# A change to a kernel

A Trainium2 kernel in raw Bass. Each change is traced through the code before it is run; then its result is given, and at the end why.

## The inputs

From the reference program:

~~~python
D_MODEL = 1024
BATCH = 1
SEQ = 256
DEPTH = 2
POOL_WINDOWS = (2, 4, 8, 16)
POOL_WIDTH = 512
POOL_GROUP = POOL_WIDTH // len(POOL_WINDOWS)
N_HEADS = 8
HEAD_DIM = 64
ATTN_WIDTH = N_HEADS * HEAD_DIM
MOBA_BLOCK = 256
MOBA_TOP_K = 3
Q_CHUNK = 64
ROPE_THETA = 10000.0
N_BRANCH = 2
IN_WIDTH = POOL_WIDTH + 3 * ATTN_WIDTH + N_BRANCH * D_MODEL
D_FF = 2816
EPS = 1e-6
NEG = -1e30
GDN_HEADS = 4
GDN_DK = 128
GDN_DV = 128
GDN_CONV = 4
GDN_CHUNK = 64
RET_HEADS = 4
RET_DK = 64
RET_DV = 128
RET_CHUNK = 64
DIL_HEADS = 4
DIL_DH = 128
DIL_PATTERNS = ((128, 1), (512, 4), (2048, 16))
DIFF_HEADS = 4
DIFF_DK = 64
DIFF_DV = 128
Q_BLOCK = 128
GDN_QK_W = GDN_HEADS * GDN_DK
GDN_V_W = GDN_HEADS * GDN_DV
GDN_CONV_W = 2 * GDN_QK_W + GDN_V_W
RET_QK_W = RET_HEADS * RET_DK
RET_V_W = RET_HEADS * RET_DV
IN0_SPLITS = (GDN_CONV_W, GDN_V_W, GDN_HEADS, GDN_HEADS, RET_QK_W, RET_QK_W, RET_V_W, RET_V_W)
IN0_W = sum(IN0_SPLITS)
MIX0_W = GDN_V_W + RET_V_W
def setup_inputs(seed=0):
    out = dict(first_inputs(seed))
    for name, value in second_inputs(seed + 1).items():
        if name != "x":
            out[name + "_2"] = value
    return out
def setup_inputs(seed=0):
    import zlib
    import numpy as np
    out = dict(_drawn_inputs(seed))
    spreads = {}
    factors = {'q_norm': 3.072,
     'k_norm': 2.902,
     'l0_ffn1_norm_2': 6.898,
     'l0_mix_norm_2': 3.474,
     'l0_gdn_norm_2': 8.0,
     'l0_ffn2_norm_2': 8.0,
     'l1_ffn1_norm_2': 8.0,
     'l1_mix_norm_2': 15.443,
     'l1_lambda_q1_2': 3.592,
     'l1_lambda_k1_2': 7.087,
     'l1_lambda_k2_2': 8.0,
     'l1_diff_norm_2': 200.0,
     'l1_ffn2_norm_2': 31.612,
     'final_norm_2': 24.286}
    for name, (base, spread) in spreads.items():
        noise = np.random.default_rng([zlib.crc32(name.encode()), seed]).standard_normal(out[name].shape)
        drawn = base * np.exp(spread * noise) if base else spread * noise
        out[name] = jnp.asarray(drawn.astype(out[name].dtype))
    for name, factor in factors.items():
        out[name] = (out[name] * factor).astype(out[name].dtype)
    return out
~~~

## The kernel

This version passes the check below. Parts that the changes do not touch are left out, as marked.

~~~python
from contextlib import ExitStack
import math
from concourse import mybir
F32 = mybir.dt.float32
F32R = mybir.dt.float32r
ALU = mybir.AluOpType
ACT = mybir.ActivationFunctionType
AX_X = mybir.AxisListType.X
P = 128
SEQ = 256
TT = SEQ // P
D = 1024
KT = D // P
# ... lines 14 to 20 stand in the diff
NEG = -1e30
PIECE = 2048
SLOTS = 3
FIRST_ORDER = (0, 2, 1, 3)
def starts(program, per_phase):
    out = [0]
    for kind in program:
# ... lines 28 to 34 stand in the diff
BT_SPLITS = {"ffn": 0, "pool_attn": 3, "delta_ret": 4, "dil_diff": 4}
TURNS = {"ffn": 1, "pool_attn": 2, "delta_ret": 1, "dil_diff": 1}
PRODUCTS = {"ffn": 1, "pool_attn": 3, "delta_ret": 1, "dil_diff": 1}
CHUNKS = {"ffn": 0, "pool_attn": 8, "delta_ret": 4, "dil_diff": 6}
ACT_EVACS = {"ffn": 0, "pool_attn": 8, "delta_ret": 8, "dil_diff": 12}
MAPS = {"ffn": 0, "pool_attn": 8, "delta_ret": 0, "dil_diff": 12}
ROUNDS = {"ffn": 0, "pool_attn": 2, "delta_ret": 0, "dil_diff": 6}
HEAD_NORMS = {"ffn": 0, "pool_attn": 2, "delta_ret": 4, "dil_diff": 4}
PROGRAM = ["ffn", "pool_attn", "ffn"] * 2 + ["ffn", "delta_ret", "ffn", "ffn", "dil_diff", "ffn"]
# ... lines 44 to 46 left out
def build(nc, program, t):
# ... lines 48 to 60 left out
    with ExitStack() as ctx:
# ... lines 62 to 65 left out
        bank = [ctx.enter_context(nc.psum_tensor(f"bank{i}", [P, 512], F32)) for i in range(8)]
# ... lines 67 to 70 left out
        xn = sb("xn", [P, TT, D])
        gain = sb("gain", [P, (len(program) + 1) * KT])
        ident = sb("ident", [P, P])
# ... lines 74 to 77 left out
        gate = sb("gate", [P, TT, CH])
# ... lines 79 to 83 left out
        mix = sb("mix", [P, MIX_FLOATS])
# ... lines 85 to 151 left out
        ot_done = sem("attention_transposed")
        gates_ready = sem("gates_ready")
        branch_ready = sem("branch_gated")
        M = {name: sem("delta_" + name) for name in (
# ... lines 156 to 162 stand in the diff
        ba_hi = sb("ba_hi", [P, KT * 8], F32R)
        ba_lo = sb("ba_lo", [P, KT * 8], F32R)
        lam_sums = sem("lambda_sums")
        lam_exp = sem("lambda_exponentials")
# ... lines 167 to 192 left out
        def retention_probs(h):
            buf = G["pr"] if h < 2 else G["decay_oa"]
# ... lines 195 to 197 left out
        A = carve(dict(probs=768, probs_t=768, u=1024, q=1024, k=1024, v=1024, sq=1024, rot=1024, qt=1024,
                       kt=1024, gates=4096, pool_w=512, pool_scale=4, qk_norm=128, pool_mean=1536,
                       mask=384, rope=256, rope_g=512, qa=1024, qb=1024))
        B = carve(dict(probs=768, probs_t=768, cq=1024, ck=1024, cv=1024, dq=1024, dk=1024, dv=1024, rot=1024, rot_q=1024,
                       cqt=1024, ckt=1024, qa=1024, qb=1024, dkt=1024, diff=1024, sq=1024, prod=256,
# ... lines 203 to 217 stand in the diff
        v_new = hid[:, :, :].rearrange("p t c -> p (t c)").rearrange("p (h e) -> p h e", h=4)
        A_PARAMS = ("pool_w", "pool_scale", "qk_norm", "pool_mean", "mask", "rope")
        tok = lambda v, d=512: v.rearrange("p (t d) -> p t d", t=TT)
        heads = lambda v, w=64: v.rearrange("p (t h d) -> p t h d", t=TT, d=w)
        def causal_map(q_t, k_t, off, width):
            return [(q_t[off:off + width, 0:P], k_t[off:off + width, 0:P]),
                    (q_t[off:off + width, P:SEQ], k_t[off:off + width, 0:SEQ])]
        @block.sync
        def _(sp):
            def load_x(j):
                tt, cols = j // 2, slice((j % 2) * 512, (j % 2 + 1) * 512)
                sp.dma_start(x[:, tt, cols], t["x"][tt * P:(tt + 1) * P, cols]).then_inc(x_in[j], 16)
# ... lines 230 to 245 left out
            for tt in range(TT):
                sp.wait_ge(xn_ready, TT * normed0[-1] + tt + 1)
                sp.dma_start(t["out"][tt * P:(tt + 1) * P, :], xn[:, tt, :]).then_inc(stored, 16)
            sp.wait_ge(stored, 16 * TT)
        @block.gpsimd
        def _(pool):
# ... lines 252 to 260 left out
            def load_pool_attn(i):
# ... lines 262 to 264 left out
                for tt in range(TT):
                    pool.dma_start(tok(A["gates"])[:, tt, :], t["a_b_gate"][i].to_broadcast([P, 2048])).then_inc(params_in, 16)
            def rotate_cq(k):
# ... lines 268 to 276 left out
                nc.gpsimd.tensor_tensor(q, q, rot, ALU.add).then_inc(cq_ready, 1)
# ... lines 278 to 281 left out
            def load_delta_ret():
                for name in G_PARAMS:
# ... lines 284 to 286 left out
                    pool.dma_start(c[:, :, 0:3], t["g_zeros"].rearrange("p (c q) -> p c q", c=4)).then_inc(params_in, 16)
            def delta_ret(k):
                h0 = head_norm0[k]
                per_head = lambda v: v.rearrange("p (n w) -> p n w", w=P)
# ... lines 291 to 297 stand in the diff
                    nc.gpsimd.tensor_tensor(lev.rearrange("p t h q -> p (t h) q"), at_m.rearrange("p t h q -> p (t h) q"),
                                            m, ALU.mult).then_inc(M["level_masked"], 1)
                head_rstd(h0 + 1, 8)
                pool.wait_ge(act_evac, evac0[k] + 8)
                gz = per_head(G["gz"])
                nc.gpsimd.tensor_tensor(gz, gz, G["gdn_norm"].unsqueeze(1).broadcast_to([P, 8, P]), ALU.mult).then_inc(M["gz_ready"], 1)
                for tt in range(TT):
                    head_rstd(h0 + 2 + tt, 4, 4 * tt)
            seen = {"pool_attn": 0, "delta_ret": 0, "dil_diff": 0}
# ... lines 307 to 342 left out
        def _(act):
# ... lines 344 to 384 left out
            def ffn(f, k):
                base = first_piece[k]
                def gates(c):
                    for tt in range(TT):
# ... lines 389 to 393 left out
                        nc.scalar.activation(gate[:, tt, :], b[:, 0:CH], ACT.Silu, scale=stat[:, 2, tt:tt + 1]).then_inc(gate_ready, 1)
# ... lines 395 to 447 left out
            def exp_map(g, i):
                act.wait_ge(max_ready, g + 1)
                pr = A["probs"][:, (g % 2) * 384:(g % 2) * 384 + 384]
# ... lines 451 to 467 left out
            def pool_attn(k, i):
# ... lines 469 to 512 left out
            def copy_banks(b0, dst, ready):
                for b in range(2):
                    ins = nc.scalar.activation(dst[:, b * 512:(b + 1) * 512], bank[b0 + b][:, :], ACT.Copy)
                ins.then_inc(M[ready], 1)
            def delta_ret(k):
                n0 = first_piece[k]
                gates, e4, scal = G["gates"], G["e4"], G["scal"]
                head = lambda v, n: v[:, n * P:(n + 1) * P]
                def take_channels(i):
                    act.wait_ge(M["ct_scaled"], i + 1)
                    if i == 2:
                        act.wait_ge(M["qk_done"], 1)
# ... lines 525 to 545 left out
                def take_t1(l):
                    for tt in range(TT):
                        act.wait_ge(M["t1_done"], TT * (l - 1) + tt + 1)
                        nc.scalar.activation(prod1[:, tt].rearrange("p h q -> p (h q)"), bank[4 + tt][:, :], ACT.Copy).then_inc(M["t1_ready"], 1)
# ... lines 550 to 556 left out
                nc.scalar.activation(ba_hi[:, :], G["ba"], ACT.Copy).then_inc(M["ba_hi"], 1)
                act.wait_ge(rstd_ready, TT * (k + 1))
                for p in range(PIECES["delta_ret"]):
# ... lines 560 to 570 left out
                    if p == 1:
# ... lines 572 to 574 left out
                        nc.scalar.activation(gates[:, 48:56], gates[:, 40:48], ACT.Exp, scale=-1.0).then_inc(M["exps_ready"], 1)
                        act.wait_ge(M["exps_ready"], 1)
                        nc.scalar.activation(gates[:, 24:32], gates[:, 24:32], ACT.Ln, bias=1.0).then_inc(M["softplus_ready"], 1)
                    if p == 3:
                        act.wait_ge(M["gcum_copied"], 1)
                        nc.scalar.activation(e4, bank[5][:, 0:16], ACT.Exp).then_inc(M["e4_ready"], 1)
                        take_channels(0)
                    if p == 4:
                        take_tokens(0, 2, tok(G["rqk_ob"]), ACT.Copy)
                        act.wait_ge(M["diff_ready"], 1)
                        nc.scalar.activation(G["decay_oa"], G["decay_oa"], ACT.Exp).then_inc(M["decay_ready"], 1)
# ... lines 586 to 588 left out
                    if p == 6:
# ... lines 590 to 592 left out
                        for h in range(4):
                            ins = nc.scalar.activation(head(G["kd"], h), psum3(6, 4)[:, h, :], ACT.Copy, scale=scal[:, 8 + h:9 + h])
                        ins.then_inc(M["kd_ready"], 1)
                        for h in range(4):
# ... lines 597 to 604 stand in the diff
                        take_channels(2)
                        take_t1(2)
                    if p == 9:
                        act.wait_ge(M["rqk_turned"], 1)
                        copy_banks(2, G["rt"], "rqk_ready")
# ... lines 610 to 640 left out
            def dil_diff(k):
# ... lines 642 to 706 left out
            for k, kind in enumerate(program):
                if k == 0:
                    act.dma_start(ident[:, :], t["ident"]).then_inc(id_in, 16)
# ... lines 710 to 738 left out
        def _(dve):
            steps = [0]
            def link(ins):
                steps[0] += 1
                ins.then_inc(dve_step, 1)
                dve.wait_ge(dve_step, steps[0])
            def split_lo(m, s):
                if isinstance(m, int) and m == 0:
                    for q in range(4):
                        part = slice(q * 512, (q + 1) * 512)
                        dve.wait_ge(hi_done if q == 3 else first_hi, 1 if q == 3 else q + 1)
                        nc.vector.tensor_tensor(w_lo[0][:, part], w_raw[0][:, part], w_hi[0][:, part].bitcast(F32),
                                                ALU.subtract).then_inc(lo_done if q == 3 else first_lo, 1)
                    return
                if isinstance(m, int) and m == 1:
                    for h in range(2):
                        part = slice(h * 1024, (h + 1) * 1024)
                        dve.wait_ge(hi_done if h else second_hi, 2 if h else 1)
                        nc.vector.tensor_tensor(w_lo[1][:, part], w_raw[1][:, part], w_hi[1][:, part].bitcast(F32),
                                                ALU.subtract).then_inc(lo_done if h else second_lo, 1)
                    return
                dve.wait_ge(hi_done, m + 1)
                nc.vector.tensor_tensor(w_lo[s][:, :], w_raw[s][:, :], w_hi[s][:, :].bitcast(F32),
                                        ALU.subtract).then_inc(lo_done, 1)
            def mean_square(k, tt):
                dve.wait_ge(ss_done, TT * k + tt + 1)
                nc.vector.tensor_scalar(stat[:, 1, tt:tt + 1], stat[:, 0, tt:tt + 1], 1.0 / D, EPS, ALU.mult, ALU.add).then_inc(mean_ready, 1)
            def norm(k, tt):
# ... lines 767 to 772 left out
                else:
                    nc.vector.tensor_scalar(xn[:, tt, :], x[:, tt, :], rstd, None, ALU.mult).then_inc(xn_ready, 1)
            def xt_low(turn, norm=None, halves=range(4)):
                for j in halves:
# ... lines 777 to 779 left out
                    if norm is None:
                        nc.vector.tensor_tensor(xt_lo[:, 4 * g:4 * g + 4, toks], psum3(4 + j, 4),
                                                xt_hi[:, 4 * g:4 * g + 4, toks].bitcast(F32), ALU.subtract).then_inc(xt_lo_done, 1)
# ... lines 783 to 789 left out
            def ffn(f, k):
                base = first_piece[k]
                def hidden(c):
                    for tt in range(TT):
                        dve.wait_ge(gate_ready, c * TT + (TT * NCH * f + tt + 1))
                        b = bank[tt if isinstance(c, int) and c == 0 else 4 + tt]
                        nc.vector.scalar_tensor_tensor(out=hid[:, tt, :], in0=b[:, CH:2 * CH], scalar=stat[:, 2, tt:tt + 1],
                                                       in1=gate[:, tt, :], op0=ALU.mult, op1=ALU.mult).then_inc(hid_ready, 1)
# ... lines 798 to 805 left out
                def ht_low(c):
# ... lines 807 to 809 left out
                    nc.vector.tensor_tensor(hidden_parts(c)[1], src.rearrange("p (k q) -> p k q", k=2),
                                            hidden_parts(c)[0].bitcast(F32), ALU.subtract).then_inc(ht_lo_done, 1)
# ... lines 812 to 837 left out
            def add_to_x(k, o, scale, split, first_bank=0):
                for j in range(4):
                    half_done(o, j, first_piece[k] + PIECES[program[k]] - 1)
                    xs = x[:, j // 2, (j % 2) * 512:(j % 2 + 1) * 512]
                    nc.vector.scalar_tensor_tensor(out=xs, in0=bank[(j + first_bank) % 4][:, :], scalar=scale, in1=xs,
                                                   op0=ALU.mult, op1=ALU.add).then_inc(x_ready, 1)
# ... lines 844 to 862 left out
            def delta_ret(k):
                n0, e0, h0 = first_piece[k], evac0[k], head_norm0[k]
                gates = G["gates"]
                per_head = lambda v: v.rearrange("p (n w) -> p n w", w=P)
                th = lambda v: v.unsqueeze(2).broadcast_to([P, 8, P])
                flat = lambda v: v.rearrange("p t h q -> p (t h) q")
                each = lambda v: v.unsqueeze(1).broadcast_to([P, 8, P])
                beta, e4, gc, scal = gates[:, 56:64], G["e4"], G["gc"], G["scal"]
                conv = G["conv"]
                tab = G["rope"].rearrange("p (c t d) -> p c t d", c=2, t=TT)
                ret = G["ret"].rearrange("p (h q) -> p h q", h=4)
                decay = per_head(G["decay_oa"])
# ... lines 875 to 881 stand in the diff
                def convolve(i, taps=(0, 1, 2)):
                    for j in taps:
                        if j == 0:
                            dve.wait_ge(M["ct_ready"], i + 1)
                        for c in range(4):
                            w = (4 * i + c) * 4 + j
                            ins = nc.vector.scalar_tensor_tensor(out=co[i % 2][:, c, :], in0=ct[i % 2][:, c, j:j + SEQ],
                                                                 scalar=conv[:, w:w + 1], in1=co[i % 2][:, c, :],
                                                                 op0=ALU.mult, op1=ALU.add)
# ... lines 891 to 894 left out
                def key_scalars():
# ... lines 896 to 900 left out
                    link(nc.vector.tensor_tensor(scal[:, 0:8], beta, hstat[:, 1, 0:8], ALU.mult))
                    nc.vector.tensor_tensor(scal[:, 8:16], scal[:, 0:8], e4[:, 8:16], ALU.mult).then_inc(M["a_ready"], 1)
                def query_scalars():
                    dve.wait_ge(M["ssq_done"], 2)
                    dve.wait_ge(M["rs_done"], 1)
                    nc.vector.tensor_scalar(scal[:, 16:24], bank[0][:, 400:408], EPS, P * EPS, ALU.add, ALU.mult)
                def mask_by_token(out, b0):
                    for n in range(8):
# ... lines 909 to 922 stand in the diff
                    nc.vector.scalar_tensor_tensor(out=pr[:, 0:SEQ], in0=bank[h % 2][:, 0:SEQ], scalar=0.125,
                                                   in1=ret[:, h, :], op0=ALU.mult, op1=ALU.mult)
                    nc.vector.scalar_tensor_tensor(out=pr[:, SEQ:384], in0=bank[h % 2][:, SEQ:384], scalar=0.125,
                                                   in1=ret[:, h, 0:P], op0=ALU.mult, op1=ALU.mult).then_inc(M["rs_ready"], 1)
                def new_values():
                    dve.wait_ge(M["vw_done"], 1)
                    nc.vector.tensor_tensor(v_new.rearrange("p h e -> p (h e)"), tok(G["u"])[:, 1, :],
                                            bank[4][:, :], ALU.subtract).then_inc(M["vn_ready"], 1)
# ... lines 931 to 933 left out
                def output_mean(tt):
                    dve.wait_ge(hsq_done, h0 + 3 + tt)
                    cols = slice(4 * tt, 4 * tt + 4)
                    nc.vector.scalar_tensor_tensor(out=hstat[:, 1, cols], in0=hstat[:, 0, cols], scalar=1.0 / P,
                                                   in1=scal[:, 16 + 4 * tt:20 + 4 * tt], op0=ALU.mult, op1=ALU.add).then_inc(hmean_ready, 1)
# ... lines 939 to 944 left out
                        ins = nc.vector.scalar_tensor_tensor(out=G["decay_oa"][:, at], in0=psum3(6 + tt, 4)[:, h, :],
                                                             scalar=hstat[:, 2, 4 * tt + h:4 * tt + h + 1],
                                                             in1=G["gz"][:, at], op0=ALU.mult, op1=ALU.mult)
                    ins.then_inc(M["half_normed"], 1)
                dve.wait_ge(M["ba_hi"], 1)
                nc.vector.tensor_tensor(ba_lo[:, :], G["ba"], ba_hi[:, :].bitcast(F32), ALU.subtract).then_inc(M["ba_split"], 1)
                dve.wait_ge(rstd_ready, TT * (k + 1))
                for tt in range(TT):
                    ins = nc.vector.tensor_scalar(rstd_diag[:, tt * P:(tt + 1) * P], ident[:, :], stat[:, 2, tt:tt + 1], None, ALU.mult)
                ins.then_inc(M["rstd_diag"], 1)
                last = PIECES["delta_ret"] - 1
                for p in range(PIECES["delta_ret"]):
                    if p == 3:
                        scale_channels(0)
                    if p == 6:
# ... lines 960 to 965 stand in the diff
                        update(6)
                    if p not in (13, 14, last):
                        ahead(n0 + p)
                    if p == 1:
                        dve.wait_ge(M["ba_t_done"], 1)
                        nc.vector.tensor_copy(G["rt"][0:8, SEQ:2 * SEQ], bank[4][0:8, 0:SEQ]).then_inc(M["ba_t_copied"], 1)
                        dve.wait_ge(M["ba_done"], 1)
                        ba = bank[5][:, 256:272].rearrange("p (t c) -> p t c", t=TT)
                        g2 = lambda a: gates[:, a:a + 8].rearrange("p (t h) -> p t h", t=TT)
                        dt = G["alog_dt"][:, 4:8]
                        nc.vector.tensor_tensor(g2(40), ba[:, :, 0:4], stat[:, 2, :].unsqueeze(2).broadcast_to([P, TT, 4]), ALU.mult)
                        for tt in range(TT):
                            ins = nc.vector.scalar_tensor_tensor(out=gates[:, 4 * tt:4 * tt + 4], in0=ba[:, tt, 4:8],
                                                                 scalar=stat[:, 2, tt:tt + 1], in1=dt, op0=ALU.mult, op1=ALU.add)
                        link(ins)
# ... lines 981 to 987 stand in the diff
                        ea = gates[:, 32:36].unsqueeze(1).broadcast_to([P, TT, 4])
                        link(nc.vector.scalar_tensor_tensor(out=g2(0), in0=g2(8), scalar=-1.0, in1=ea, op0=ALU.mult, op1=ALU.mult))
                        link(nc.vector.tensor_scalar(gates[:, 48:56], gates[:, 48:56], 1.0, None, ALU.add))
                        nc.vector.reciprocal(beta, gates[:, 48:56]).then_inc(M["g_ready"], 1)
                        nc.vector.tensor_tensor(per_head(G["decay_oa"]), G["before"].unsqueeze(1).broadcast_to([P, 8, P]),
                                                th(gates[:, 0:8]), ALU.mult).then_inc(M["ug_ready"], 1)
                    if p == 2:
                        dve.wait_ge(M["sums_done"], 1)
                        nc.vector.tensor_copy(gc, bank[5][:, 0:8]).then_inc(M["gcum_copied"], 1)
                        dve.wait_ge(M["rstd_row_ready"], 1)
                    if p == 3:
                        dve.wait_ge(M["diff_done"], 1)
                        dve.wait_ge(M["gcum_copied"], 1)
                        for i in range(8):
                            ins = nc.vector.scalar_tensor_tensor(out=decay[:, i, :], in0=psum3(6 + i // 4, 4)[:, i % 4, :],
                                                                 scalar=gc[:, i:i + 1], in1=G["below"], op0=ALU.subtract, op1=ALU.add)
                        ins.then_inc(M["diff_ready"], 1)
                        convolve(0)
                    if p == 4:
                        dve.wait_ge(act_evac, e0 + 2)
                        rope(heads(G["rqk_ob"]), heads(G["rg"]), tab[:, 0], tab[:, 1], 64).then_inc(qk_ready, 1)
                    if p == 5:
                        key_scalars()
                        dve.wait_ge(M["at_done"], 1)
# ... lines 1012 to 1024 stand in the diff
                        qd = G["qdt"].rearrange("p (h q) -> p h q", h=4)
                        nc.vector.tensor_tensor(qd, qd, co[1][:, :, P:SEQ], ALU.mult).then_inc(M["qd_ready"], 1)
                    if p == 9:
                        update(2)
                        convolve(2, (0, 1))
                        update(3)
                    if p == 10:
                        query_scalars()
                        decay_scores(0)
                        decay_scores(1)
                        update(4)
                    if p == 11:
# ... lines 1037 to 1042 stand in the diff
                        dve.wait_ge(act_evac, e0 + 6)
                        nc.vector.tensor_tensor(G["rqk_ob"], G["rqk_ob"], G["rg"], ALU.mult).then_inc(M["half_normed"], 1)
                        first_state()
                        new_values()
# ... lines 1047 to 1058 left out
            def dil_diff(k):
# ... lines 1060 to 1065 left out
                def rotate(name, j, tables, w):
                    dve.wait_ge(act_evac, e0 + 2 * j + 2)
                    rope(heads(B[name], w), heads(B["rot"], w), tables[:, 0], tables[:, 1], w).then_inc(qk_ready, 1)
# ... lines 1069 to 1085 left out
                nc.vector.tensor_reduce(lam[:, 0:2], prods, AX_X, ALU.add).then_inc(lam_sums, 1)
# ... lines 1087 to 1090 left out
                def head_mean_square(h):
                    dve.wait_ge(hsq_done, head_norm0[k] + h + 1)
                    nc.vector.tensor_scalar(hstat[:, 1, 2 * h:2 * h + 2], hstat[:, 0, 2 * h:2 * h + 2], 1.0 / P, EPS,
                                            ALU.mult, ALU.add).then_inc(hmean_ready, 1)
# ... lines 1095 to 1155 left out
            def head_mean(c, sq, n, w, scale, eps):
                dve.wait_ge(hsq_done, c + 1)
                link(nc.vector.tensor_reduce(hstat[:, 0, 0:n], sq.rearrange("p (n w) -> p n w", w=w), AX_X, ALU.add))
                nc.vector.tensor_scalar(hstat[:, 1, 0:n], hstat[:, 0, 0:n], scale, eps, ALU.mult, ALU.add).then_inc(hmean_ready, 1)
# ... lines 1160 to 1162 left out
            def rope(x, rot, cos, sin, w):
# ... lines 1164 to 1169 left out
            def soft(g, scale, mask):
                pr = A["probs"][:, (g % 2) * 384:(g % 2) * 384 + 384]
# ... lines 1172 to 1174 left out
                nc.vector.scalar_tensor_tensor(out=pr, in0=bank[4 + g % 2][:, 0:384], scalar=scale, in1=mask,
                                               op0=ALU.mult, op1=ALU.add).then_inc(s_masked, 1)
                dve.wait_ge(s_masked, g + 1)
                nc.vector.tensor_reduce(negmax[:, g % 2, 0:1], pr[:, 0:P], AX_X, ALU.max, negate=True)
                nc.vector.tensor_reduce(negmax[:, g % 2, 1:2], pr[:, P:3 * P], AX_X, ALU.max, negate=True).then_inc(max_ready, 1)
# ... lines 1180 to 1186 left out
            def pair_low(c, src, dst):
                dve.wait_ge(bt_hi_done, c + 1)
                nc.vector.tensor_tensor(dst[1], psum3(src, 2), dst[0].bitcast(F32), ALU.subtract).then_inc(bt_lo_done, 1)
# ... lines 1190 to 1200 left out
            def pool_attn(k, i):
                n0, g0, c0, o0 = first_piece[k], map0[k], head_norm0[k], out0[k]
                rg = A["rope_g"].rearrange("p (w c t d) -> p w c t d", w=2, c=2, t=TT)
                gates = tok(A["gates"])
# ... lines 1205 to 1207 left out
                def rotate(which, name):
                    head_scale(c0 + which, 16, 64, A[name].rearrange("p (n w) -> p n w", w=64))
                    rope(heads(A[name]), heads(A["rot"]), rg[:, which, 0], rg[:, which, 1], 64).then_inc(qk_ready, 1)
                last = PIECES["pool_attn"] - 1
                for p in range(last + 1):
# ... lines 1213 to 1237 left out
                    if p in (9, 11, 13, 15):
                        j = (p - 1) // 2
                        for tt in range(TT):
# ... lines 1241 to 1245 left out
                            nc.vector.scalar_tensor_tensor(out=gs, in0=bank[2 * (j % 2) + tt][:, :], scalar=stat[:, 2, tt:tt + 1],
                                                           in1=gs, op0=ALU.mult, op1=ALU.add).then_inc(gate_added, 1)
                    if p == 17:
                        dve.wait_ge(gates_ready, 2 * i + 1)
                        for j in range(4):
                            tt, cols = j // 2, slice((j % 2) * 512, (j % 2 + 1) * 512)
                            half_done(o0, j, n0 + 17)
                            nc.vector.tensor_tensor(xn[:, tt, cols], bank[j][:, :], gates[:, tt, cols], ALU.mult).then_inc(branch_ready, 1)
                    if p == 19:
                        dve.wait_ge(gates_ready, 2 * i + 2)
                        for j in range(4):
                            tt, cols = j // 2, slice((j % 2) * 512, (j % 2 + 1) * 512)
# ... lines 1258 to 1260 left out
                            nc.vector.tensor_tensor(xn[:, tt, cols], xn[:, tt, cols], g1, ALU.add).then_inc(merged_ready, 1)
# ... lines 1262 to 1292 left out
        def _(pe):
# ... lines 1294 to 1325 left out
            def ffn(f, k, n0):
# ... lines 1327 to 1490 left out
            def pool_attn(k, i):
# ... lines 1492 to 1572 left out
            def delta_ret(k):
                n0, e0 = first_piece[k], evac0[k]
                rt = G["rt"].rearrange("p (c q) -> p c q", c=4)
# ... lines 1576 to 1578 left out
                mm = nc.tensor.matmul
# ... lines 1580 to 1590 left out
                        ins = nc.tensor.transpose(bank[5][:, 256 + tt * 8:264 + tt * 8], G["rt"][0:8, SEQ + tt * P:SEQ + (tt + 1) * P],
                                                  ident[0:8, 0:8])
                    ins.then_inc(M["ba_done"], 1)
                def spread_rstd():
                    pe.wait_ge(M["rstd_diag"], 1)
                    mm(bank[4][:, 256:512], G["ones"], rstd_diag, start=True, stop=True).then_inc(M["rstd_row_done"], 1)
# ... lines 1597 to 1612 left out
                def channel_products(rhs, b0, done):
                    for tt in range(TT):
                        a = slice(tt * P, (tt + 1) * P)
                        for h in range(4):
                            ins = mm(bank[b0 + tt][:, h * P:(h + 1) * P], co[0][:, h, a], rhs[:, h, a], start=True, stop=True)
                    ins.then_inc(M[done], 1)
                def turn_channels(src, b0):
                    for tt in range(TT):
# ... lines 1621 to 1650 stand in the diff
                    b = bank[h % 2]
                    if h >= 2:
                        pe.wait_ge(M["rs_ready"], h - 1)
                    mm(b[:, 0:SEQ], rt[rows, 2 + c, 0:P], rt[rows, c, 0:SEQ], start=True, stop=True)
                    mm(b[:, SEQ:384], rt[rows, 2 + c, P:SEQ], rt[rows, c, P:SEQ], start=True, stop=True).then_inc(M["rs_done"], 1)
                def retention_outputs():
                    for h in range(4):
                        pr, cols = retention_probs(h), slice(h * P, (h + 1) * P)
# ... lines 1659 to 1666 left out
                def solved():
                    for tt in range(TT):
                        pe.wait_ge(M["x_updated"], 10 + tt + 1)
# ... lines 1670 to 1680 left out
                def second_tile_state():
                    pe.wait_ge(M["s_ready"], 1)
                    per_head_1(bank[4], lambda h: wt[:, h, :], lambda h: state[:, h, :], True).then_inc(M["vw_done"], 1)
                    pe.wait_ge(M["qd_ready"], 1)
# ... lines 1685 to 1688 left out
                def channels_piece(i, half):
# ... lines 1690 to 1694 left out
                    for c in range(4):
                        out = psum3(b0 + c // 2, 2)[:, c % 2, :]
                        for q in range(4):
                            kt_ = 4 * half + q
                            cols = slice(q * 512 + c * P, q * 512 + (c + 1) * P)
# ... lines 1700 to 1727 left out
                def quarter(p, c):
# ... lines 1729 to 1738 left out
                    if at == (5, 1):
                        pe.wait_ge(M["e4_ready"], 1)
                        pe.wait_ge(M["rstd_row_ready"], 1)
                        pe.wait_ge(M["co_ready"], 1)
                        channel_products(co[0], 4, "at_done")
                        pe.wait_ge(M["diff_ready"], 1)
# ... lines 1745 to 1755 stand in the diff
                        pe.wait_ge(M["kbe_ready"], 1)
                        level_b(1)
                    if at == (8, 1):
                        pe.wait_ge(M["ct_scaled"], 3)
                        pe.wait_ge(M["co_ready"], 2)
                        channel_products(co[1], 2, "qk_done")
# ... lines 1762 to 1765 left out
                    if at == (9, 0):
                        pe.wait_ge(M["qk_masked"], 1)
# ... lines 1768 to 1830 left out
                def before(tt):
# ... lines 1832 to 1845 left out
            def dil_diff(k):
# ... lines 1847 to 1894 left out
                def before(tt):
# ... lines 1896 to 1946 left out
def ffn_pieces(w_up, w_down):
    import numpy as np
    ups = []
    for c in range(NCH):
        cols = np.r_[c * CH:(c + 1) * CH, DFF + c * CH:DFF + (c + 1) * CH]
# ... lines 1952 to 1963 left out
def rope_table(width):
    import numpy as np
    half = width // 2
    inv = np.float32(1.0) / np.power(np.float32(10000.0), np.arange(half, dtype=np.float32) * np.float32(2.0 / width))
# ... lines 1968 to 1989 left out
def delta_ret_pieces(w, w_out):
    k, q, rqk, v, rv, rg, gz = (up_pieces(w, slice(c, c + 512)) for c in (512, 0, 2056, 1024, 2568, 3080, 1536))
    out = [rqk[0:1], k, rqk[1:2], q, v, rv, rg, gz]
    return out + [down_pieces(w_out[512:]), down_pieces(w_out[:512])]
def delta_ret_constants():
# ... lines 1995 to 2006 stand in the diff
    q, k = np.arange(SEQ)[:, None], np.arange(SEQ)[None, :]
    causal = two_tiles(np.where(k <= q, 0.0, NEG).astype(np.float32))
    dist = q - k
    count = ((dist >= 0) & (dist <= 128)) + 0.0 + ((dist >= 0) & (dist % 4 == 0)) + ((dist >= 0) & (dist % 16 == 0))
    log_count = two_tiles(np.where(count > 0, np.log(np.maximum(count, 1)), NEG).astype(np.float32))
    return {"b_mask": causal, "b_mask_dil": log_count, "b_rope": rope_table(64), "b_rope_wide": rope_table(128),
            "ident": np.eye(P, dtype=np.float32), "a_pool_mean": pool_means(), "a_mask": causal,
            "a_rope": rope_table(64)}
def kernel(**inputs):
# ... lines 2016 to 2028 left out
    conv = np.concatenate([a["l0_conv_w_2"][:, c:c + 512] for c in (512, 0, 1024)], 1)
# ... lines 2030 to 2053 left out
~~~

## The check

Each version is built for the chip and then run in the instruction-level simulator with its race detector on. The run must end, and the outputs must be finite and agree with the reference within bounds. A version can fail by a data race, a semaphore race, a deadlock, NaN or inf, wrong values, a read of memory that it has not written, or a refusal by the build. The simulator fills memory that was never written with NaN and refuses most reads of bytes that still belong to an earlier tile.

## Change 1, to the kernel above

~~~diff
--- before.py
+++ after.py
@@ -14,7 +14,7 @@
 DFF = 2816
 LAMBDA_INIT = 0.8 - 0.6 * math.exp(-0.3)
 DIL_SCALE = 128 ** -0.5
-MIX_FLOATS = 21760
+MIX_FLOATS = 22016
 CH = 256
 NCH = DFF // CH
 EPS = 1e-6
@@ -28,7 +28,7 @@
         out.append(out[-1] + per_phase[kind])
     return out
 NORMED = {"ffn": 0, "pool_attn": 0, "delta_ret": 0, "dil_diff": 0}
-N_PARAMS = {"ffn": 0, "pool_attn": 8, "delta_ret": 13, "dil_diff": 6}
+N_PARAMS = {"ffn": 0, "pool_attn": 8, "delta_ret": 14, "dil_diff": 6}
 ROPES = {"ffn": 0, "pool_attn": 2, "delta_ret": 1, "dil_diff": 3}
 QK_TURNS = {"ffn": 0, "pool_attn": 2, "delta_ret": 0, "dil_diff": 4}
 O_TURNS = {"ffn": 0, "pool_attn": 1, "delta_ret": 4, "dil_diff": 4}
@@ -156,7 +156,7 @@
             "ba_hi", "ba_split", "ba_t_done", "ba_t_copied", "ba_done", "abs_ready", "exps_ready", "softplus_ready", "g_ready", "ug_ready", "sums_done",
             "gcum_copied", "e4_ready", "rstd_diag", "rstd_row_done", "rstd_row_ready", "diff_done", "diff_ready", "decay_ready", "row_exp",
             "ct_scaled", "ct_ready", "conv_ready", "co_ready", "q_squared", "ssq_done", "a_ready", "co_turned", "kd_ready", "kbe_ready", "vb_ready",
-            "at_done", "at_ready", "xt0_ready", "x0_turned", "x0_ready", "qk_done", "qk_masked", "qd_ready",
+            "at_done", "at_ready", "at_turned", "sides_ready", "qk_done", "qk_masked", "qd_ready",
             "level_masked", "t1_done", "t1_ready", "y_done", "x_updated", "u_done", "u_ready", "wt_done", "wt_ready",
             "rqk_turned", "rqk_ready", "rs_done", "rs_ready", "ro_done", "ro_ready", "half_normed", "vw_done", "vn_ready",
             "ds_done", "s_ready", "o_done", "gz_ready")}
@@ -203,15 +203,16 @@
                        mask=384, mask_dil=384, rope=256, rope_wide=512, lambdas=256, diff_norm=128, lam=8))
         B_PARAMS = ("mask", "mask_dil", "rope", "rope_wide", "lambdas", "diff_norm")
         G = carve(dict(ct_co=4120, kd=512, kbe=512, wt=512, qdt=512, u=1024, vb=1024, gz=1024, rqk_ob=1024, rv=1024,
-                       rg=1024, decay_oa=1024, rt=1024, pr=768, inv=1024, inv_t=1024, prod1=1024,
-                       ones=128, before=128, after=128, below=128, level=896, ret=1024, rope=256,
-                       gdn_norm=128, conv=48, alog_dt=8, ba=64, gates=64, e4=16, gc=8, rstd_row=256, scal=24))
-        G_PARAMS = ("ones", "before", "after", "below", "level", "ret", "rope", "gdn_norm", "conv", "alog_dt", "ba")
+                       rg=1024, decay_oa=1024, rt=1024, pr=768, mixed=1024, inv_t=1024, prod1=1024,
+                       ones=128, before=128, after=128, below=128, level=896, sides=768, ret=1024, rope=256,
+                       gdn_norm=128, conv=48, alog_dt=8, ba=64, gates=64, e4=16, gc=8, scal=24))
+        G_PARAMS = ("ones", "before", "after", "below", "level", "sides", "ret", "rope", "gdn_norm", "conv", "alog_dt", "ba")
         ct = [G["ct_co"][:, i * 1036:(i + 1) * 1036].rearrange("p (c q) -> p c q", c=4) for i in range(2)]
         co = [G["ct_co"][:, 2072 + i * 1024:2072 + (i + 1) * 1024].rearrange("p (c q) -> p c q", c=4) for i in range(2)]
         mats = lambda v: v.rearrange("p (t h q) -> p t h q", t=TT, h=4)
-        inv, inv_t, prod1, lev = (mats(G[name]) for name in ("inv", "inv_t", "prod1", "gz"))
+        mixed, inv_t, prod1, lev = (mats(G[name]) for name in ("mixed", "inv_t", "prod1", "gz"))
         rstd_diag = G["rt"][:, 0:SEQ]
+        rstd_row = gate[:, 0, :]
         at_m = mats(xn[:, 0, :])
         qk_m = mats(xn[:, 1, :])
         state = gate[:, :, :].rearrange("p t c -> p (t c)").rearrange("p (h e) -> p h e", h=4)
@@ -291,7 +292,7 @@
                 head_rstd(h0, 8)
                 for l in range(1, 7):
                     if l == 1:
-                        pool.wait_ge(M["at_ready"], 1)
+                        pool.wait_ge(M["sides_ready"], 1)
                     else:
                         pool.wait_ge(M["t1_done"], TT * (l - 1))
                     m = G["level"][:, l * P:(l + 1) * P].unsqueeze(1).broadcast_to([P, 8, P])
@@ -597,8 +598,6 @@
                             ins = nc.scalar.activation(head(G["kbe"], h), psum3(7, 4)[:, h, :], ACT.Copy, scale=e4[:, 4 + h:5 + h])
                         ins.then_inc(M["kbe_ready"], 1)
                     if p == 7:
-                        act.wait_ge(M["x0_turned"], 1)
-                        copy_banks(4, G["inv"], "x0_ready")
                         silu_conv(1)
                         square_channels(1)
                     if p == 8:
@@ -875,7 +874,7 @@
                 def scale_channels(i):
                     dve.wait_ge(used, n0 + CONV_PIECES[i] + 2)
                     b0 = 2 if i == 2 else 0
-                    row = G["rstd_row"].unsqueeze(1).broadcast_to([P, 2, SEQ])
+                    row = rstd_row.unsqueeze(1).broadcast_to([P, 2, SEQ])
                     for b in range(2):
                         ins = nc.vector.tensor_tensor(ct[i % 2][:, 2 * b:2 * b + 2, 3:259], psum3(b0 + b, 2), row, ALU.mult)
                     ins.then_inc(M["ct_scaled"], 1)
@@ -909,14 +908,19 @@
                         ins = nc.vector.scalar_tensor_tensor(out=flat(out)[:, n, :], in0=psum3(b0 + n // 4, 4)[:, n % 4, :],
                                                              scalar=scal[:, n:n + 1], in1=decay[:, n, :], op0=ALU.mult, op1=ALU.mult)
                     return ins
+                def side(l):
+                    return G["sides"][:, (l - 1) * P:l * P]
                 def update(l):
                     for tt in range(TT):
                         dve.wait_ge(M["y_done"], TT * (l - 1) + tt + 1)
+                        a = inv_t[:, tt].rearrange("p h q -> p (h q)")
+                        ins = nc.vector.tensor_tensor(a, a, bank[6 + tt][:, :], ALU.subtract)
                         if l < 6:
-                            a = inv[:, tt].rearrange("p h q -> p (h q)")
-                            nc.vector.tensor_tensor(a, a, bank[6 + tt][:, :], ALU.subtract)
-                        a = inv_t[:, tt].rearrange("p h q -> p (h q)")
-                        nc.vector.tensor_tensor(a, a, bank[4 + tt][:, :], ALU.subtract).then_inc(M["x_updated"], 1)
+                            link(ins)
+                            ins = nc.vector.tensor_tensor(mixed[:, tt], inv_t[:, tt], side(l + 1).unsqueeze(1).broadcast_to([P, 4, P]), ALU.mult)
+                        ins.then_inc(M["x_updated"], 1)
+                def keep_upper():
+                    nc.vector.tensor_tensor(flat(inv_t), flat(inv_t), each(G["before"]), ALU.mult)
                 def decay_scores(h):
                     dve.wait_ge(M["rs_done"], h + 1)
                     pr = retention_probs(h)
@@ -960,6 +964,7 @@
                         scale_channels(1)
                     if p == 8:
                         scale_channels(2)
+                        update(1)
                     if p == 10:
                         convolve(2, (2,))
                     if p == 12:
@@ -981,7 +986,7 @@
                         link(nc.vector.tensor_scalar(gates[:, 8:16], gates[:, 0:8], -1.0, None, ALU.mult))
                         nc.vector.tensor_tensor(gates[:, 16:24], gates[:, 0:8], gates[:, 8:16], ALU.max).then_inc(M["abs_ready"], 1)
                         dve.wait_ge(M["rstd_row_done"], 1)
-                        nc.vector.tensor_copy(G["rstd_row"], bank[4][:, 256:512]).then_inc(M["rstd_row_ready"], 1)
+                        nc.vector.tensor_copy(rstd_row, bank[4][:, 256:512]).then_inc(M["rstd_row_ready"], 1)
                         dve.wait_ge(M["softplus_ready"], 1)
                         link(nc.vector.scalar_tensor_tensor(out=gates[:, 8:16], in0=gates[:, 0:8], scalar=0.0,
                                                             in1=gates[:, 24:32], op0=ALU.max, op1=ALU.add))
@@ -1012,13 +1017,17 @@
                         dve.wait_ge(M["decay_ready"], 1)
                         dve.wait_ge(M["a_ready"], 1)
                         mask_by_token(at_m, 4).then_inc(M["at_ready"], 1)
-                        dve.wait_ge(M["at_ready"], 1)
+                    if p == 6:
+                        for tt in range(TT):
+                            dve.wait_ge(M["at_turned"], tt + 1)
+                            a = xn[:, 0, tt * 512:(tt + 1) * 512]
+                            ins = nc.vector.tensor_tensor(a, a, bank[4 + tt][:, :], ALU.add)
+                        link(ins)
                         link(nc.vector.tensor_tensor(flat(inv_t), flat(at_m), each(G["level"][:, 0:P]), ALU.mult))
-                        nc.vector.tensor_tensor(flat(inv_t), each(ident[:, :]), flat(inv_t), ALU.subtract).then_inc(M["xt0_ready"], 1)
-                    if p == 6:
+                        link(nc.vector.tensor_tensor(flat(inv_t), each(ident[:, :]), flat(inv_t), ALU.subtract))
+                        nc.vector.tensor_tensor(flat(mixed), flat(inv_t), each(side(1)), ALU.mult).then_inc(M["sides_ready"], 1)
                         convolve(1)
                     if p == 8:
-                        update(1)
                         dve.wait_ge(M["qk_done"], 1)
                         mask_by_token(qk_m, 2).then_inc(M["qk_masked"], 1)
                         dve.wait_ge(M["row_exp"], 1)
@@ -1037,6 +1046,8 @@
                         decay_scores(2)
                         decay_scores(3)
                         update(5)
+                        dve.wait_ge(M["x_updated"], 10)
+                        keep_upper()
                     if p == 13:
                         head_mean(h0 + 1, G["rv"], 8, P, 1.0 / P, EPS)
                         head_scale(h0 + 1, 8, P, per_head(G["rqk_ob"]))
@@ -1621,30 +1632,28 @@
                         for c in range(4):
                             ins = nc.tensor.transpose(bank[b0 + tt][:, c * P:(c + 1) * P], src[:, c, tt * P:(tt + 1) * P], ident[:, :])
                     ins.then_inc(M["co_turned"], 1)
-                def turn_inverse():
-                    pe.wait_ge(M["xt0_ready"], 1)
+                def turn_system():
+                    pe.wait_ge(M["at_ready"], 1)
                     for t2 in range(TT):
                         for h in range(4):
-                            ins = nc.tensor.transpose(bank[4 + t2][:, h * P:(h + 1) * P], inv_t[:, t2, h, :], ident[:, :])
-                    ins.then_inc(M["x0_turned"], 1)
+                            ins = nc.tensor.transpose(bank[4 + t2][:, h * P:(h + 1) * P], at_m[:, t2, h, :], ident[:, :])
+                        ins.then_inc(M["at_turned"], 1)
                 def level_a(l):
                     pe.wait_ge(M["level_masked"], l)
                     for tt in range(TT):
                         if l == 1:
-                            pe.wait_ge(M["x0_ready"], 1)
+                            pe.wait_ge(M["sides_ready"], 1)
                         else:
                             pe.wait_ge(M["x_updated"], TT * (l - 2) + tt + 1)
                         for h in range(4):
-                            ins = mm(bank[4 + tt][:, h * P:(h + 1) * P], lev[:, tt, h, :], inv[:, tt, h, :], start=True, stop=True)
+                            ins = mm(bank[4 + tt][:, h * P:(h + 1) * P], lev[:, tt, h, :], mixed[:, tt, h, :], start=True, stop=True)
                         ins.then_inc(M["t1_done"], 1)
                 def level_b(l):
                     for tt in range(TT):
                         pe.wait_ge(M["t1_ready"], TT * (l - 1) + tt + 1)
                         for h in range(4):
                             cols = slice(h * P, (h + 1) * P)
-                            if l < 6:
-                                mm(bank[6 + tt][:, cols], inv_t[:, tt, h, :], prod1[:, tt, h, :], start=True, stop=True)
-                            ins = mm(bank[4 + tt][:, cols], prod1[:, tt, h, :], inv_t[:, tt, h, :], start=True, stop=True)
+                            ins = mm(bank[6 + tt][:, cols], mixed[:, tt, h, :], prod1[:, tt, h, :], start=True, stop=True)
                         ins.then_inc(M["y_done"], 1)
                 def retention_scores(h):
                     c, rows = h // 2, slice(64 * (h % 2), 64 * (h % 2) + 64)
@@ -1745,11 +1754,10 @@
                         pe.wait_ge(hsq_done, head_norm0[k] + 1)
                         square_sums(bank[6])
                     if at == (6, 1):
+                        turn_system()
                         pe.wait_ge(M["row_exp"], 1)
                         pe.wait_ge(M["a_ready"], 1)
                         turn_channels(co[0], 6)
-                    if at == (7, 1):
-                        turn_inverse()
                     if at == (7, 3):
                         level_a(1)
                     if at == (8, 0):
@@ -1995,12 +2003,13 @@
     import numpy as np
     i, j = np.arange(P)[:, None], np.arange(P)[None, :]
     f = lambda m: np.asarray(m, np.float32)
-    levels = [f((i >> (l + 1) == j >> (l + 1)) & ((i >> l) % 2 == 0) & ((j >> l) % 2 == 1)) for l in range(7)]
+    levels = [f((i ^ j) >> l == 1) for l in range(6)] + [f((i >> 6) > (j >> 6))]
+    sides = [f((i >> l == j >> l) & np.where((i >> l) % 2 == 0, i >= j, i <= j)) for l in range(1, 7)]
     gamma = 1.0 - 2.0 ** (-5.0 - np.arange(4, dtype=np.float64))
     d = np.arange(SEQ)[None, :] - np.arange(P)[:, None]
     ret = [f(np.where(d >= 0, g ** np.maximum(d, 0), 0.0)) for g in gamma]
     return {"g_ones": f(np.ones((P, P))), "g_before": f(i <= j), "g_after": f(i > j),
-            "g_below": f(np.where(i <= j, 0.0, NEG)), "g_level": np.concatenate(levels, 1),
+            "g_below": f(np.where(i <= j, 0.0, NEG)), "g_level": np.concatenate(levels, 1), "g_sides": np.concatenate(sides, 1),
             "g_ret": np.concatenate(ret, 1), "g_rope": rope_table(64), "g_zeros": np.zeros((P, 12), np.float32)}
 def constants():
     import numpy as np
~~~

### Trace

1. Hunks in order.
- `MIX_FLOATS` goes to 22016, and delta_ret's `N_PARAMS` goes to 14.
- Semaphores `xt0_ready`, `x0_turned`, `x0_ready` become `at_turned`, `sides_ready`.
- The carve drops `inv` and `rstd_row` and adds `mixed` and `sides`. `rstd_row` becomes `gate[:, 0, :]`.
- Pool level 1 waits on `sides_ready`.
- ACT loses the banks 4/5 copy.
- `update` keeps only `inv_t`, reads banks 6/7 and writes `mixed`. `keep_upper` is new.
- `update(1)` moves to the head of p 8.
- At p 6 the DVE adds the transpose from banks 4/5 into `at_m`, then builds `inv_t` and `mixed`.
- `keep_upper()` follows `update(5)`.
- PE gets `turn_system` at (6,1), and `level_a` and `level_b` use `mixed`.
- Level masks are redefined and `g_sides` is added.

2. Does the carve fit? ct_co 4120; kd, kbe, wt, qdt bring 6168; u, vb, gz, rqk_ob, rv 11288; rg, decay_oa, rt 14360; pr 15128; mixed, inv_t, prod1 18200; four 128s 18712; level 19608; sides 20376; ret 21400; rope 21656; gdn_norm 21784; conv, alog_dt, ba 21904; gates, e4, gc, scal 22016. This equals `MIX_FLOATS`. Growth is 1 KiB per partition; the full SBUF total cannot be formed.

3. Do the loads count up? `G_PARAMS` now has 12 names, plus two `g_zeros` loads, which gives 14. `sides` is 6 x 128 = 768 wide, matching `np.concatenate(sides, 1)`. The transport of `g_sides` into `t` is left out.

4. Is `gate[:, 0, :]` free for rstd? The previous ffn's gates are consumed on the DVE after `gate_ready`, and a chain of waits leads from its `hid_ready` through PE and ACT back to the DVE before the DVE writes `rstd_row`. The last read is `scale_channels(2)` at p 8. `state` overlays `gate`, but `first_state()` is called in the p 13 block. The shape is [P, 256], as before. Closed.

5. Is the algebra right? `at_m` becomes S = A^T + A. The diagonal doubles, but no level mask contains it. `inv_t` starts as I - S*level0, so its upper half is X^T and its lower half X. At level l, `mixed` has even blocks X_e (i >= j) and odd blocks X_o^T (i <= j). With B = A_oe, `level_a` gives lev^T mixed = [[0, B^T X_o^T], [B X_e, 0]]. `level_b` gives mixed^T prod1, whose lower block is X_o B X_e and whose upper block is its transpose. Both halves of `inv_t` update correctly. Index check: `side(1)` is the first mask, and `update(l)` uses `side(l + 1)`, so the last one used is `side(6)` from `update(5)`.

6. Level 6: the mask keeps only i>>6 > j>>6, so lev^T is upper only and the product is upper only. `keep_upper` multiplies by `before` (i <= j), removing X from the lower half. The final `inv_t` is X^T, provided that `update(6)` sees the masked values.

7. `turn_system`: PE waits `at_ready` 1, so the DVE has finished reading banks 4/5. Each `at_turned` covers one bank, and the DVE adds into xn[0:512] while PE reads only the second half and writes bank 5. `level_a(1)` waits `sides_ready` before overwriting banks 4/5. The two adds end in `link(ins)`, and the following multiply, subtract and side product are each linked. Other users of banks 4/5 between pieces 6 and 7 are left out.

8. `update(l)`, middle trip l = 3: it waits y_done 5, then 6. It subtracts bank 6+tt into `inv_t`, links, writes `mixed[:, tt]` and increments `x_updated` to 5, then 6. PE finished reading that tt's `mixed` at `y_done`. `level_a(4)` waits 5 and 6 before reading. The next write of banks 6/7 waits `t1_ready`, which follows `t1_done`, which follows `x_updated`. `level_b(1)` waits `kbe_ready`, so ACT has left banks 6/7. Closed.

9. `update(1)` at the head of p 8: could it starve PE? It needs `level_b(1)` at (8,0), whose printed waits are `kbe_ready` and `t1_ready`. `scale_channels(2)` is issued before it, so ACT's `ct_scaled` 3 can arrive. The bodies of `ahead` and the placement of `take_t1(1)` are left out; the printed lines show no cycle.

10. Pool at l = 1 reads `at_m` after `sides_ready`, which follows the linked adds. Later levels wait `t1_done` 2(l-1), so `lev` is no longer being read. Closed.

11. `keep_upper`, p 11. The lines are `update(5)`, then `dve.wait_ge(M["x_updated"], 10)`, then `nc.vector.tensor_tensor(flat(inv_t), flat(inv_t), each(G["before"]), ALU.mult)`. The wait covers its reads: 2 x 5 = 10 increments. Its own write carries neither `then_inc` nor `link`. What is the next DVE instruction? The block holding `head_mean(h0 + 1, ...)`, `first_state()` and `new_values()` is p 13. At p 12 the loop runs `update(6)` first, before `ahead(n0 + p)`. So the next DVE instruction is `tensor_tensor(a, a, bank[6], ALU.subtract)`, reading `inv_t[:, 0]`.

12. Can `y_done` 11 order it indirectly? `y_done` 11 follows `t1_ready` 11, which follows `t1_done` 11, which follows `x_updated` 9 and `level_masked` 6; the latter follows `t1_done` 10. All of these can be met by increments made before `keep_upper` finishes. No DVE increment exists between `keep_upper` and `update(6)`, so no hidden PE, ACT or Pool wait could observe its completion. The only remaining order is DVE issue order.

13. Is issue order enough? The Trainium skill's VectorE page says that the DRAIN does not make a same-engine read-after-write safe and that the semaphore, one intervening DVE op or `NEURON_RT_DBG_FORCE_STRICT_ORDERING=1` each remove the stale read it measured. No op intervenes before the tt = 0 subtract. For tt = 1 one op intervenes, but still no semaphore. The kernel itself waits in such places: `link` inside `update` and the `x_updated` 10 wait just before `keep_upper`. The suspicion stays open and becomes the finding.

14. Weighing: algebra, carve, parameter count and bank handovers hold. The fault is the write of `inv_t` by `keep_upper` against its read and rewrite by `update(6)`, with no semaphore on any path and on every schedule. A race detector that tracks DVE completion should report it. If same-engine order were accepted, the result would be correct. A data race is forecast.

Verdict before the run: it fails with a data race (chance of passing: 20 in 100).

### Result

The version failed with a data race.

~~~text
RaceCondition: Single-core race (core 0)
READ(mix) without proper synchronization with prior op WRITE(mix) which is DVE instruction #1570, but this READ is only synchronized with DVE instructions through #1569.
Prior Instruction I-3418 : DVE TensorTensor wait:S[delta_x_updated]>=10 out=[dt.float32@mix_set+16152:[[22016, 128], [1, 1024]]] in=[dt.float32@mix_set+16152:[[22016, 128], [1, 1024]], dt.float32@mix_set+18328:[[22016, 128], [0, 8], [1, 128]]] op=AluOpType.mult 
Current Instruction I-3420 : DVE TensorTensor wait:S[delta_y_done]>=11 out=[dt.float32@mix_set+16152:[[22016, 128], [1, 512]]] in=[dt.float32@mix_set+16152:[[22016, 128], [1, 512]], dt.float32@bank6_set:[[512, 128], [1, 512]]] op=AluOpType.subtract  update:S[delta_x_updated]++1
~~~

## Trying a fix

Steps 11 to 13 found it: I-3418, DVE instruction #1570, is the multiply in `keep_upper`; I-3420 is the bank 6 subtract of `update(6)`, ordered only through #1569. The multiply needs a completion increment and a DVE wait before that read, which `link` supplies.

~~~diff
--- before.py
+++ after.py
@@ -921,5 +921,5 @@
                         ins.then_inc(M["x_updated"], 1)
                 def keep_upper():
-                    nc.vector.tensor_tensor(flat(inv_t), flat(inv_t), each(G["before"]), ALU.mult)
+                    link(nc.vector.tensor_tensor(flat(inv_t), flat(inv_t), each(G["before"]), ALU.mult))
                 def decay_scores(h):
                     dve.wait_ge(M["rs_done"], h + 1)
~~~

`link` makes the multiply increment `dve_step` and the DVE wait for that count, so both subtracts of `update(6)` read the finished mask. `x_updated` keeps its counts of 10, 11 and 12. The added wait depends only on the multiply, whose own wait is met by `update(5)`, so it adds no cycle. The risk is a second fault in bank traffic or in code left out, masked so far by the stop at I-3420. Chance of passing: 88 in 100.

The patched version passed the check.

The run confirms that `link` closes the race and that no further fault was hidden behind it in the simulator; the patched version was not run on a chip. The patch cures the fault: the second operation now waits for a real completion. It keeps the whole change.

## Why change 1 failed

The deciding rule comes from the message and from the Trainium skill's VectorE page: DVE issue order does not complete a same-engine read-after-write, and DRAIN is no fence. Before the change, the last write of `inv_t` ahead of `update(6)` carried an `x_updated` increment, on which `level_a(6)` waited before the chain that leads to `y_done`.

Harm on a chip is unclear. For a wide tile, the page measured stale reads at the tail of the previous write; its other case is a `[P,1]` statistic used as a scalar operand. Here the adjacent read takes the first half, and the tail half is read after one intervening op. That footprint was not run on hardware.

The trace in hindsight. The forecast of a data race was right. Step 11 decided it by finding the unsignalled write and `update(6)` as the next DVE instruction. Step 12 closed the indirect paths, and step 13 supplied the rule.

One statement in step 7 is false: the side product at p 6 is not linked. It carries `.then_inc(M["sides_ready"], 1)`, and only the second add, the multiply and the subtract go through `link`. PE and Pool wait on `sides_ready`, so nothing in the forecast changes. The carve sum 22016, the 14 parameters and the `y_done` and `x_updated` values recount correctly.

Steps 3, 7 and 9 rest partly on left-out lines: the transport of `g_sides`, other users of banks 4 and 5, and `ahead` with `take_t1(1)`. The patched version differs from the failing one only by `link`, so in the simulator its pass settles those doubts, and the algebra of steps 5 and 6 to within the check's bounds.

To carry over. When a change adds a DVE write of a buffer between two existing steps, in place or not, check that the completion of that write is waited for, directly or through a chain of waits, before the next read of those bytes on the DVE or on another engine. A wait placed before the write on an older counter covers only earlier operations, not the write itself.
